# A change to a kernel

A Trainium2 kernel in raw Bass. Each change is traced through the code before it is run; then its result is given, and at the end why.

## The inputs

From the reference program:

~~~python
D_MODEL = 1024
BATCH = 1
SEQ = 512
DEPTH = 1
POOL_WINDOWS = (2, 4, 8, 16)
N_POOL_GROUPS = len(POOL_WINDOWS)
POOL_GROUP = D_MODEL // 8
POOL_WIDTH = POOL_GROUP * N_POOL_GROUPS
HEAD_DIM = 64
N_HEADS = D_MODEL // HEAD_DIM
N_KV_GROUPS = 2
HEADS_PER_GROUP = N_HEADS // N_KV_GROUPS
ATTN_WIDTH = N_HEADS * HEAD_DIM
N_NSA_BRANCHES = 3
KV_WIDTH = N_NSA_BRANCHES * 2 * N_KV_GROUPS * HEAD_DIM
CMP_BLOCK = 32
CMP_STRIDE = 16
CMP_HIDDEN = 128
SLC_BLOCK = 64
SLC_TOP_N = 8
WINDOW = 512
Q_BLOCK = 32
ROPE_THETA = 10000.0
SCALE = HEAD_DIM ** -0.5
FORCE_BONUS = 1000.0
NEG_INF = -1e30
N_MERGE = 2
OFF_Q = POOL_WIDTH
OFF_KV = OFF_Q + ATTN_WIDTH
OFF_NSA_G = OFF_KV + KV_WIDTH
OFF_MERGE_G = OFF_NSA_G + N_NSA_BRANCHES * N_HEADS
IN_WIDTH = OFF_MERGE_G + N_MERGE * D_MODEL
D_FF = 2752
CONV_WIDTH = 3
EPS = 1e-6
DEPTH_2 = 2
DA_HEADS = 8
DA_HEAD_DIM = 64
DA_WIDTH = DA_HEADS * 2 * DA_HEAD_DIM
SSD_WIDTH = D_MODEL
SSD_HEAD_DIM = 64
SSD_GROUPS = 2
SSD_STATE = 128
def setup_inputs(seed=0):
    out = dict(first_inputs(seed))
    for name, value in second_inputs(seed + 1).items():
        if name != "x":
            out[name + "_2"] = value
    return out
def setup_inputs(seed=0):
    import zlib
    import numpy as np
    out = dict(_drawn_inputs(seed))
    spreads = {}
    factors = {'q_norm_w': 8.0,
     'k_norm_w': 8.0,
     'cmp_b1': 8.0,
     'conv_b': 3.392,
     'norm_a_2': 3.36,
     'conv_b_a_2': 4.269,
     'ssd_norm_a_2': 5.769,
     'lambda_q1_a_2': 5.325,
     'lambda_k1_a_2': 8.0,
     'subln_a_2': 8.0,
     'norm_c_2': 8.0,
     'b_in_c_2': 6.68,
     'sinks_c_2': 21.776,
     'final_norm_2': 7.983,
     'd_skip_a_2': 8.0}
    for name, (base, spread) in spreads.items():
        noise = np.random.default_rng([zlib.crc32(name.encode()), seed]).standard_normal(out[name].shape)
        drawn = base * np.exp(spread * noise) if base else spread * noise
        out[name] = __import__('jax').numpy.asarray(drawn.astype(out[name].dtype))
    for name, factor in factors.items():
        out[name] = (out[name] * factor).astype(out[name].dtype)
    return out
~~~

## The kernel

This version passes the check below. Parts that the changes do not touch are left out, as marked.

~~~python
from contextlib import ExitStack
import numpy as np
import concourse.bass as bass
from concourse import mybir
F32 = mybir.dt.float32
F32R = mybir.dt.float32r
ACT = mybir.ActivationFunctionType
ALU = mybir.AluOpType
AX = mybir.AxisListType.X
P = 128
S = 512
D = 1024
# ... lines 13 to 15 left out
NEG = -1e30
# ... lines 17 to 33 left out
SSD_H = 16
CH = S // P
# ... lines 36 to 50 left out
def pack_params(a):
# ... lines 52 to 67 left out
        return np.concatenate([v, v], axis=0)
# ... lines 69 to 76 left out
        "convw_g": np.concatenate([tiles(cw[t, :DFF]) for t in range(3)], axis=1),
        "convw_v": np.concatenate([value_tiles(cw[t, DFF:]) for t in range(3)], axis=1),
        "convb_g": tiles(cb[:DFF]), "convb_v": value_tiles(cb[DFF:]),
        "norm_a": tiles(a["norm_a_2"]),
        "conv_a": np.concatenate([tiles(a["conv_w_a_2"][0, t]) for t in range(4)], axis=1),
        "convb_a": tiles(a["conv_b_a_2"]),
        "dt_bias": rows(a["dt_bias_a_2"].T), "a_log": rows(a["a_log_a_2"].T),
        "d_skip": tiles(np.repeat(a["d_skip_a_2"][0], HD)),
        "ssd_norm": tiles(a["ssd_norm_a_2"]),
        "lam": rows(np.stack([a["lambda_q1_a_2"][0], a["lambda_k1_a_2"][0],
                              a["lambda_q2_a_2"][0], a["lambda_k2_a_2"][0]], axis=1)),
        "subln": tiles(a["subln_a_2"]), "norm_c": tiles(a["norm_c_2"]),
        "b_q": tiles(b_in[:1024]), "b_k": tiles(b_in[1024:1152]), "b_v": tiles(b_in[1152:1280]), "b_g": tiles(b_in[OFF_G_C:]),
        "sinks": np.tile(a["sinks_c_2"][0][None, :], (P, 1)),
        "final": tiles(a["final_norm_2"]),
    }
# ... lines 93 to 99 stand in the diff
    CCOL[_n] = _o
    _o += _c
NCON = _o
def make_consts():
    f = np.float32
    i = np.arange(P)
    freqs = (f(10000.0) ** (-np.arange(32, dtype=f) / f(32))).astype(f)
    ang = (np.arange(S, dtype=f)[:, None] * freqs[None, :]).astype(f)
    cos = np.cos(ang.astype(np.float64)).T
    sin = np.sin(ang.astype(np.float64)).T
    perm = np.zeros((P, P), f)
    for j in range(P):
        perm[j ^ 32, j] = 1.0
    t = np.arange(S).reshape(TT, P).T
    end = np.arange(NCMP) * CMP_STRIDE + CMP_BLOCK - 1
    ok = end[None, None, :] <= t[:, :, None]
    rc = np.zeros((P, 4, 16), f)
    for g, w in enumerate(POOL_WINDOWS):
        rc[:, g, :] = 1.0 / np.minimum(np.arange(16) + 1, w)
    sel = np.zeros((P, SSD_H, P), f)
    selp = np.zeros((P, 8, P), f)
    for h in range(SSD_H):
        sel[h, h, :] = 1.0
        selp[h, h // 2, 64 * (h % 2):64 * (h % 2) + 64] = 1.0
    c = np.arange(512)
    rel = (c[None, :] - 384) - i[:, None]
    c2 = np.arange(256)
    rel2 = (c2[None, :] - 128) - i[:, None]
    got = {
        "ident": np.eye(P), "ones": np.ones((P, P)), "eps1": np.full((P, 1), EPS1), "eps2": np.full((P, 1), EPS2),
        "halves": (i[:, None] // 64 == np.arange(2)[None, :]).astype(f),
        "maskc": np.where(ok, 0.0, NEG).reshape(P, -1), "keepc": ok.reshape(P, -1).astype(f),
        "cos": np.concatenate([cos] * 4), "sin": np.concatenate([-sin, sin] * 2),
# ... lines 133 to 139 stand in the diff
    return np.ascontiguousarray(np.concatenate([got[n] for n, _ in CONSTS], axis=1), dtype=f)
WEIGHTS = ["w_in", "pool_w", "cmp_w1", "cmp_w2", "w_pool_br", "w_attn_br", "w_o", "w_up", "w_down",
           "w_in_a_2", "w_out_a_2", "w_in_c_2", "w_out_c_2"]
AHEAD = 2
TOTAL_ITEMS = 112
def two_blocks(nc, x, par, con, fin, w, out):
    ctx = ExitStack()
    K = 1024
    base = nc.sbuf_base
    base += -base % 64
    room = nc.sbuf_usable_end - base
    def at(name, offset, shape, dt=F32):
        size = 4 * int(np.prod(shape))
        assert offset + size <= room, (name, offset + size, room)
        return nc.alloc_sbuf_tensor_at(name, [P] + list(shape), dt, offset=base + offset)
    def sem(name):
        return ctx.enter_context(nc.semaphore(name))
    W_RAW, W_HI, W_LO, X_AT, H_HI, H_LO, Y, PAR_AT, CON_AT = (0, 16 * K, 32 * K, 48 * K, 64 * K, 80 * K, 96 * K,
# ... lines 158 to 169 left out
    identr = at("identr", CON_AT + 1024, [128], F32R)
# ... lines 171 to 174 left out
    def pcol_at(name, t, rows=P):
        return parm[0:rows, bass.ds(PCOL[name] + t, 1)]
    bank = [ctx.enter_context(nc.psum_tensor(f"bank{i}", [P, S], F32)) for i in range(8)]
# ... lines 178 to 259 left out
    got_con, got_wrow = sem("got_con"), sem("got_wrow")
# ... lines 261 to 296 left out
    class HalfNorm:
# ... lines 298 to 409 left out
        def spread(self, pe, h):
            pe.wait_ge(n_inv, self.c["inv"] + 2 * h + 2)
            out = bank[(self.a, self.b)[h] + 1]
            for t in range(2 * h, 2 * h + 2):
                mm = pe.transpose(out[:, P * t:P * t + P], rrn[:, t:t + 1].to_broadcast([P, P]), ident[:, :])
# ... lines 415 to 444 left out
    SM = Y + 84 * K + 512
# ... lines 446 to 451 left out
    rtx = at("rtx", SM + 928, [TT])
    rrx = at("rrx", SM + 1568, [TT])
    kcb = at("kcb", SM + 960, [2, 64])
    nm = at("nm", SM + 1472, [2, TT])
    sm = at("sm", SM + 1504, [2, TT])
    rs = at("rs", SM + 896, [2, TT])
    gel = at("gel", SM + 1600, [2, 2, NCMP])
    w2d = at("w2d", SM + 2112, [128])
    w2v = at("w2v", SM + 2624, [64])
    caus = at("caus", SM + 1536, [S])
    oh = at("oh", Y + 32 * K, [KT, S], F32R)
    ol = at("ol", Y, [KT, S], F32R)
    pct = at("pct", SC_AT, [4, S])
    pr = at("pr", SC_AT + 8 * K, [2, 1280])
    vc = at("vc", SC_AT + 18 * K, [2, 4, HD])
    sc_all = at("sc_all", Y, [4 * S])
# ... lines 468 to 474 stand in the diff
                                                sem("r_norm"), sem("r_done"))
    vcz_ready, v_high, v_low, g_gate = sem("vcz_ready"), sem("v_high"), sem("v_low"), sem("g_gate")
    kd_high, kd_low, q_hi, q_lo = sem("kd_high"), sem("kd_low"), sem("q_hi"), sem("q_lo")
    c_win, c_mm, c_gelu, c_out, c_pad = sem("c_win"), sem("c_mm"), sem("c_gelu"), sem("c_out"), sem("c_pad")
    c_cell, c_soft, c_p, c_turn = sem("c_cell"), sem("c_soft"), sem("c_p"), sem("c_turn")
    ROPE = 16 * 9
    r_swap = [sem("r_swap0"), sem("r_swap1")]
    def roped(n):
        return kr[:, n, :] if n < 3 else qt[:, n - 3, :]
    def rope_in(act, n, src, weight):
        p = n % 2
        if n >= 2:
            act.wait_ge(r_done, n - 1)
        act.activation(kw[:, p, :], src, ACT.Copy, scale=weight)
        act.activation(sq[:, p, :], src, ACT.Square).then_inc(r_z, 1)
    def rope_mm(pe, n):
# ... lines 491 to 509 left out
    def wide(act, n):
# ... lines 511 to 513 left out
        act.activation(rwide[:, n % 2, :, :].rearrange("p t (h d) -> p t h d", h=2),
                       rq[:, 8 * n:8 * n + 8].rearrange("p (t h) -> p t h", h=2).unsqueeze(3)
                       .to_broadcast([P, TT, 2, HD]), ACT.Copy).then_inc(r_wide, 1)
# ... lines 517 to 553 left out
    def cmp_in(dve, j, src):
        dve.wait_ge(c_cell, 2 * j + 1)
        dve.wait_ge(c_pad, 3)
        for i in range(TT):
            ins = dve.tensor_tensor(sc[j][:, i, :, 0:NCMP],
                                    src[:, P * i:P * i + P].rearrange("p (h n) -> p h n", n=32)[:, :, 0:NCMP],
                                    mc[:, i:i + 1, :].to_broadcast([P, 4, NCMP]), ALU.add)
        dch(dve, ins)
        dve.sem_inc(c_cell, 1)
    def cmp_sub(dve, j):
        dch(dve, dve.tensor_reduce(cmx[:, :], cmp_cells(j), AX, ALU.max))
        dve.tensor_tensor(cmp_cells(j), cmp_cells(j), cmx[:, :].unsqueeze(2).to_broadcast([P, 16, NCMP]),
# ... lines 566 to 577 left out
    def cmp_prob(dve, j):
        flat_crs = crs[:, :, :].rearrange("p t h -> p (t h)")
        dch(dve, dve.tensor_tensor(cmp_cells(j), cmp_cells(j), flat_crs.unsqueeze(2).to_broadcast([P, 16, NCMP]),
                                   ALU.mult))
        head = sc[j][:, 0, :, 0:NCMP]
        dve.tensor_tensor(head, head, keep[:, 0:1, :].to_broadcast([P, 4, NCMP]), ALU.mult).then_inc(c_p, 1)
# ... lines 584 to 586 left out
    def block1_front():
# ... lines 588 to 592 left out
        def _(sp):
# ... lines 594 to 604 left out
            for dst, name in ((cosr, "cos"), (sinr, "sin"), (halves, "halves"), (ones, "ones")):
                n = dst.shape[1]
                sp.dma_start(dst[:, :], con[:, CCOL[name]:CCOL[name] + n]).then_inc(got_rope, 16)
            for dst, name in ((mc, "maskc"), (keep, "keepc")):
                sp.dma_start(dst[:, :, :], con[:, CCOL[name]:CCOL[name] + TT * NCMP].rearrange(
# ... lines 610 to 625 left out
        def _(pe):
# ... lines 627 to 635 left out
            pe.wait_ge(got_con, CON_K)
# ... lines 637 to 678 left out
            for n in range(KT):
# ... lines 680 to 697 left out
                if n == 1:
# ... lines 699 to 701 left out
                    for a in range(2):
# ... lines 703 to 705 left out
                        mm.then_inc(c_mm, 1)
                if n == 2:
# ... lines 708 to 713 left out
                    mm.then_inc(c_mm, 1)
# ... lines 715 to 723 left out
        def _(act):
            act.dma_start(ident[:, :], con[:, CCOL["ident"]:CCOL["ident"] + 128]).then_inc(got_con, 16)
            act.dma_start(parm[:, :], par).then_inc(got_con, 16)
# ... lines 727 to 734 left out
            act.wait_ge(got_con, CON_K)
            act.activation(identr[:, :], ident[:, :], ACT.Copy)
# ... lines 737 to 796 left out
            for n in range(KT):
                if n == 2:
                    act.wait_ge(c_mm, 2)
# ... lines 800 to 815 left out
        def _(dve):
# ... lines 817 to 877 left out
            for n in range(1, KT):
                if n == 3:
                    dve.wait_ge(c_mm, 3)
# ... lines 881 to 900 left out
        def _(pool):
# ... lines 902 to 910 left out
            pool.wait_ge(c_mm, 2)
            pool.memset(sc_all[:, :], 0.0).then_inc(c_pad, 1)
            for n in range(5, 11):
                rope_swap(pool, n)
                if n == 8:
                    pool.wait_ge(c_mm, 3)
                    pool.memset(caus[:, 0:S - P], 0.0).then_inc(c_pad, 1)
    def windows(eng, a, own=None):
        src = kr[:, 0, :] if a == 0 else vcz[:, :]
        m = src.rearrange("p (m b) -> p b m", b=CMP_STRIDE)
        for half in range(2):
            for odd in range(2):
                for g in range(2):
                    rows, to = slice(HD * g, HD * g + HD), slice(HD * odd, HD * odd + HD)
                    c0 = PCOL["pos"] + 32 * a + 16 * half + odd
                    ins = eng.tensor_tensor(win[to, a, 8 * half:8 * half + 8, NCMP * g:NCMP * g + NCMP],
                                            m[rows, odd::2, half:half + NCMP],
                                            parm[rows, c0:c0 + 15:2].unsqueeze(2).to_broadcast([HD, 8, NCMP]),
# ... lines 929 to 956 left out
    p_pad, p_mean, p_landed, g_landed = sem("p_pad"), sem("p_mean"), sem("p_landed"), sem("g_landed")
    gch = Chain("pool_own")
    PIECES = 4 * (PV_T + GATE_T)
    def block1_attention():
# ... lines 961 to 963 left out
        TURN_AT = {1: 1, 5: 2, 8: 3}
        def done_pieces(u):
            return sum(SHARE[v % len(SHARE)] for v in range(min(u + 1, UNITS)))
        assert done_pieces(UNITS) == PIECES
        def done_tiles(u):
            return done_pieces(u) // 4
        def drained_in(t):
            return min(u for u in range(UNITS + 2) if done_tiles(u - 1) > t)
        def queries_low(eng, p, own):
            eng.wait_ge(q_hi, p + 1)
            for e in range(2):
                rows, other = slice(HD * e, HD * e + HD), slice(HD - HD * e, P - HD * e)
                own(eng, eng.tensor_tensor(qs[other, p % 2, e, :], qt[rows, p, :],
                                           qs[rows, p % 2, e, :].bitcast(F32), ALU.subtract))
            eng.sem_inc(q_lo, 1)
        @block.sync
# ... lines 980 to 987 stand in the diff
        @block.gpsimd
        def _(pool):
# ... lines 990 to 998 stand in the diff
                    if (drained_in(t - 1) if t else -1) <= 4 * p - 3 < drained_in(t):
                        queries_low(pool, p, gch)
            for g, wd in enumerate(POOL_WINDOWS):
                queries_due(g)
                pool.wait_ge(drained, m0 + g + 1)
                if g:
                    pool.wait_ge(spilled, 16 * g)
                src, step, flip = pu, 1, 0
                while step < wd:
                    to = pa[:, flip, :]
                    gch(pool, pool.tensor_tensor(to[:, 16:16 + S], src[:, 16:16 + S], src[:, 16 - step:16 + S - step],
                                                 ALU.add))
                    src, step, flip = to, 2 * step, 1 - flip
                pool.tensor_tensor(stage[:, 0:16], src[:, 16:32], rc[:, g, :], ALU.mult)
                gch(pool, pool.tensor_scalar(stage[:, 16:S], src[:, 32:16 + S], 1.0 / wd, 1.0, ALU.mult, ALU.mult))
                gch(pool, pool.tensor_tensor(stage[:, :], stage[:, :], pu[:, 16:16 + S], ALU.subtract))
# ... lines 1015 to 1185 left out
        def _(dve):
            def maxima(u, rows):
                if u >= 2 and rows[0] == 0:
                    dve.wait_ge(p_exp, 4 * (u - 1))
                for i in rows:
                    dve.wait_ge(s_done, 4 * u + i + 1)
                    masked_least(dve, score_rows(i), caus[:, S - P * (i + 1):S], 1.0,
# ... lines 1193 to 1201 left out
                    part = pr[:, u % 2, POFF[i]:POFF[i] + P * (i + 1)]
                    dve.tensor_scalar(part, part, rs[:, u % 2, i:i + 1], None, ALU.mult).then_inc(p_scaled, 1)
            def low(u, n):
                dve.wait_ge(t_high, 3 * u + n + 1)
                for src, to in turned(n):
                    ins = dve.tensor_tensor(ptl[to], src, pth[to].bitcast(F32), ALU.subtract)
                ins.then_inc(t_low, 1)
            def out_sum(h):
                rows = slice(HD * (h % 2), HD * (h % 2) + HD)
                dve.wait_ge(o_half, h + 1)
                dve.tensor_tensor(osum[rows, :], bank[6][0:HD, :], osum[rows, :], ALU.add).then_inc(o_out, 1)
            def out_low(p):
                if p == 3:
                    dve.wait_ge(p_mean, PV_T)
                if p == NH // 2 - 1:
                    dve.wait_ge(spilled, 16 * (PV_T + GATE_T))
# ... lines 1218 to 1224 stand in the diff
            rope_out(dve, 10)
            maxima(0, range(TT))
            scale_r(dve, 10)
            cmp_in(dve, 3, bank[5])
            scaled(0)
            split_lo(dve, n0 + 1)
            for u in range(UNITS + 2):
                if 1 <= u <= UNITS:
                    low(u - 1, 0)
                    low(u - 1, 1)
                if u + 1 < UNITS:
                    maxima(u + 1, range(2))
                if u % 2 and u >= 3:
                    out_sum((u - 3) // 2)
                if u + 1 < UNITS:
                    maxima(u + 1, range(2, TT - 1))
# ... lines 1241 to 1274 left out
    def block1_merge():
# ... lines 1276 to 1287 left out
        def _(pool):
# ... lines 1289 to 1295 left out
            pool.dma_start(pm[:, :, :], aside[0:PV_T].rearrange("t p n -> p t n")).then_inc(p_landed, 16)
            pool.dma_start(pw[:, :, :], w["pool_w"].rearrange("g c d -> c g d")).then_inc(p_landed, 16)
            pool.wait_ge(pv_done, UNITS)
            gates(0)
            for i in range(1, MI):
                pool.wait_ge(g_full, AHEAD + 4 * i)
                gates(i)
        @block.tensor
        def _(pe):
            for i in range(MI):
                c = 4 * (i % 2)
                a, b = n0 + 2 * i, n0 + 2 * i + 1
                if i == 0:
                    pe.wait_ge(p_exp, 4 * UNITS)
                elif i > 1:
                    pe.wait_ge(g_pool, AHEAD + 2 * (i - 1))
                item_ready(pe, a)
                if i == 0:
                    for k in range(KT):
                        pe.wait_ge(o_low, k + 1)
                        if k == 5:
                            pe.wait_ge(p_landed, 48)
                            pe.wait_ge(t_low, 3 * UNITS)
                            for g in range(4):
                                if g == 2:
                                    pe.wait_ge(o_out, NH)
                                    pe.wait_ge(drained, m0)
                                pe.matmul(bank[4 + g][:, :], pw[:, g, :], pm[:, g, :], start=True, stop=True) \
                                    .then_inc(p_mm, 1)
                        for t in range(2):
                            mm = passes(pe, bank[c + t][:, :], (whi[:, a % 2, k, P * t:P * t + P],
                                                                wlo[:, a % 2, k, P * t:P * t + P]),
                                        (oh[:, k, :], ol[:, k, :]), k == 0, k == KT - 1)
                            if k == KT - 1:
                                mm.then_inc(tiles, 1)
                else:
                    for t in range(2):
                        tile_of(pe, a, t, bank[c + t][:, :], (oh, ol)).then_inc(tiles, 1)
                item_ready(pe, b)
                pe.wait_ge(p_out, 4)
                if i >= 2:
# ... lines 1337 to 1496 left out
        def gate(act, j, f, rows=slice(0, P), to=slice(0, P)):
            act.wait_ge(f_conv, 4 * f + 2)
            act.activation(cg[to, j, :], cg[rows, j, :], ACT.Silu).then_inc(f_silu, 1)
        def product(dve, j, f, rows=slice(0, P)):
# ... lines 1501 to 1504 left out
        def high(act, j, f, rows=slice(0, P)):
# ... lines 1506 to 1555 left out
    def ffn_down(weight, eps_col):
# ... lines 1557 to 1562 left out
        def _(sp):
            with sp.Fori(0, MI // 2) as i:
                for c in range(2):
                    for part in range(PER):
# ... lines 1567 to 1572 left out
                        else:
                            pr_ = [(s[:, 0:FT - 16, :], v[:, 16:FT, cols]),
                                   (s[:, FT - 16, :], mat[FT * P:DFF, cols].unsqueeze(0).to_broadcast([2, FREST, IC]))]
# ... lines 1576 to 1753 left out
    def diff_values():
# ... lines 1755 to 1782 left out
        def _(act):
            act.wait_ge(drained, m0)
            act.dma_start(dist[:, :], con[:, CCOL["dist"]:CCOL["dist"] + S]).then_inc(got_con, 16)
# ... lines 1786 to 1804 left out
    def diff_attention(m1):
# ... lines 1806 to 1922 left out
        def _(dve):
# ... lines 1924 to 1946 left out
            dve.wait_ge(got_con, CON2)
# ... lines 1948 to 1958 left out
                    split_lo(dve, n0 + h // 2 + 1)
            split_lo(dve, n0 + 5)
        return q0, lambda pe: values(pe, DA_H - 1), lambda act: out_head(act, DA_H - 1)
    xbc = at("xbc", Y + 64 * K, [12, S])
    xtok = at("xtok", Y + 32 * K, [CH, D])
    btok = at("btok", Y + 48 * K, [CH, 2, P])
    cbt = at("cbt", Y + 52 * K, [2, S])
    xpad = at("xpad", Y + 56 * K, [2, 2, CH, P])
    sqa = at("sqa", Y + 80 * K, [3, S])
    cx = at("cx", SC_AT, [2, S])
    daf = at("daf", SC_AT + 4 * K, [S])
    spx = at("spx", SC_AT + 6 * K, [S])
    dtf = at("dtf", SC_AT + 8 * K, [S])
    csf = at("csf", SC_AT + 10 * K, [S])
    prevt = at("prevt", SC_AT, [CH - 1, D])
    xdec = at("xdec", SC_AT + 12 * K, [2, S])
# ... lines 1975 to 1987 stand in the diff
    zc = at("zc", Y + 8 * K, [S])
    eb = at("eb", Y + 10 * K, [S])
    sqb = at("sqb", Y + 4 * K, [2, S])
    selp = at("selp", Y + 16 * K, [8, P], F32R)
    mtt = at("mtt", Y + 24 * K, [2, S])
    yo = at("yo", Y + 28 * K, [S])
    sz = at("sz", Y + 30 * K, [S])
    ssb = [at("ssb0", Y + 14 * K, [S]), at("ssb1", Y + 48 * K, [S])]
    b_id, b_conv, b_silu = sem("b_id"), sem("b_conv"), sem("b_silu")
    dt_a, cs_done, cs_t, cs_tok, cl_mm, cl_exp = (
        sem("dt_a"), sem("cs_done"), sem("cs_t"), sem("cs_tok"), sem("cl_mm"),
# ... lines 1999 to 2005 stand in the diff
    def ssd_inputs(q0, last_values, last_head):
        n0, m0 = new_items(7), new_tiles(13)
        mat = w["w_in_a_2"]
        v = mat.rearrange("(k p) n -> p k n", p=P)
        @block.sync
        def _(sp):
            with sp.Fori(0, 3) as i:
                for j in range(2):
                    load_item(sp, n0 + j, i, full_item(n0 + j, mat, 0, OFF_XBC + IC * j + 2 * IC * i))
            b = n0 + 6
            s_ = wraw[:, b % 2]
            load_item(sp, b, 0, [(s_[:, 0:4, 0:SSD_H], v[:, 0:4, OFF_DT:OFF_DT + SSD_H]),
                                 (s_[:, 4:8, 0:SSD_H], v[:, 4:8, OFF_DT:OFF_DT + SSD_H])])
        @block.tensor
        def _(pe):
            def tile(t):
                if t % 2 == 0:
                    item_ready(pe, n0 + t // 2)
                pe.wait_ge(drained, m0 - 3 + t)
                tile_of(pe, n0 + t // 2, t % 2, bank[t % 4][:, :], H).then_inc(tiles, 1)
# ... lines 2026 to 2031 left out
            def widen(h):
                if h >= 3:
                    pe.wait_ge(e_prod, AHEAD + q0 + h - 2)
                spread(pe, bank[5 + h % 3], lambda t: rra[:, t, h:h + 1].to_broadcast([P, P])).then_inc(a_spread, 1)
# ... lines 2036 to 2066 left out
            for k in range(KT):
                for part in H:
                    mm = pe.matmul(bank[4][0:LO + SSD_H, :], whi[:, (n0 + 6) % 2, k, 0:LO + SSD_H], part[:, k, :],
# ... lines 2070 to 2072 left out
        def _(act):
# ... lines 2074 to 2081 left out
                act.activation(xbc[:, t, :], cx[:, t % 2, :], ACT.Silu).then_inc(b_silu, 1)
            def gate(h):
                act.activation(sga[:, h, :], sga[:, h, :], ACT.Silu).then_inc(e_silu, 1)
            def square(h):
                if h >= 3:
                    act.wait_ge(a_used, h - 2)
                act.activation(sqa[:, h % 3, :], q2[:, h, :], ACT.Square).then_inc(a_sq, 1)
            def high(h):
                act.wait_ge(e_prod, AHEAD + q0 + h + 1)
                act.activation(ah[:, h, :], q2[:, h, :], ACT.Copy).then_inc(e_high, 1)
            act.wait_ge(t_done, T2 + STEPS)
            act.wait_ge(o2_out, DA_H - 1)
            act.wait_ge(drained, m0)
            ach(act, act.activation(pick[:, :], ident[:, 0:SSD_H], ACT.Copy))
            act.activation(pick[LO:LO + SSD_H, :], ident[LO:LO + SSD_H, LO:LO + SSD_H], ACT.Copy)
            for h in range(3):
# ... lines 2098 to 2104 stand in the diff
            gate(4)
            first_tap(1)
            channel(0)
            split_hi(act, n0 + 2)
            for h in range(3, 6):
                square(h)
            first_tap(2)
            channel(1)
            for h in range(5, DA_H):
                gate(h)
            first_tap(3)
            channel(2)
            split_hi(act, n0 + 3)
            square(6)
            square(7)
            first_tap(4)
# ... lines 2121 to 2151 left out
            ach(act, act.activation(spx[0:SSD_H, :], daf[0:SSD_H, :], ACT.Abs))
            ach(act, act.activation(spx[0:SSD_H, :], spx[0:SSD_H, :], ACT.Exp, scale=-1.0))
            ach(act, act.activation(spx[0:SSD_H, :], spx[0:SSD_H, :], ACT.Ln, bias=ones[0:SSD_H, 0:1]))
            act.activation(na[0:SSD_H, :], pcol("a_log", rows=SSD_H), ACT.Exp).then_inc(dt_a, 1)
            split_hi(act, n0 + 8)
        @block.vector
        def _(dve):
# ... lines 2159 to 2222 left out
            dve.tensor_tensor(whi[:, dt, :, LO:LO + SSD_H], wraw[:, dt, :, 0:SSD_H],
                              whi[:, dt, :, 0:SSD_H].bitcast(F32), ALU.subtract).then_inc(w_lo_done, 1)
# ... lines 2225 to 2233 left out
            dch(dve, dve.tensor_scalar(daf[0:SSD_H, :], bank[4][0:SSD_H, :], pcol("dt_bias", rows=SSD_H), None,
                                       ALU.add))
            dve.tensor_tensor(daf[0:SSD_H, :], bank[4][LO:LO + SSD_H, :], daf[0:SSD_H, :], ALU.add).then_inc(drained, 1)
            split_lo(dve, n0 + 8)
            dve.wait_ge(dt_a, 1)
            dch(dve, dve.scalar_tensor_tensor(out=dtf[0:SSD_H, :], in0=daf[0:SSD_H, :], scalar=0.0,
                                              in1=spx[0:SSD_H, :], op0=ALU.max, op1=ALU.add))
            dch(dve, dve.tensor_scalar(daf[0:SSD_H, :], dtf[0:SSD_H, :], na[0:SSD_H, :], -1.0, ALU.mult, ALU.mult))
            for c in range(CH):
                cs = slice(P * c, P * c + P)
                ins = dve.tensor_tensor_scan(csf[0:SSD_H, cs], ones[0:SSD_H, :], daf[0:SSD_H, cs], 0.0,
# ... lines 2245 to 2248 left out
    def residual_states(ready):
# ... lines 2250 to 2260 left out
        def _(pe):
            def tile(t):
                if t % 2 == 0:
                    item_ready(pe, n0 + t // 2)
                if t >= 2:
                    pe.wait_ge(drained, m0 + t - 1)
                tile_of(pe, n0 + t // 2, t % 2, bank[PROJ_A[t]][:, :], (ah, al), ready=ready if t == 0 else None) \
                    .then_inc(tiles, 1)
            def turn(t):
                if t >= 3:
                    pe.wait_ge(x_tok, t - 2)
                for c in range(CH):
# ... lines 2273 to 2289 left out
            for g in range(2):
                for c in range(CH):
# ... lines 2292 to 2298 left out
            for c in range(CH):
                cs = slice(P * c, P * c + P)
                pe.transpose(bank[4][:, SSD_H * c:SSD_H * c + SSD_H], csf[0:SSD_H, cs], ident[0:SSD_H, 0:SSD_H])
                mm = pe.transpose(bank[4][:, 64 + SSD_H * c:64 + SSD_H * c + SSD_H], dtf[0:SSD_H, cs],
                                  ident[0:SSD_H, 0:SSD_H])
# ... lines 2304 to 2307 left out
            pe.matmul(bank[4][:, 128:192], ident[:, P - 1:P].to_broadcast([P, P]),
                      cst[:, :, :].rearrange("p c h -> p (c h)"), start=True, stop=True).then_inc(cl_mm, 1)
            tile(4)
            pe.wait_ge(x_tok, 10)
            pe.wait_ge(cb_done, 2)
            state(0)
            state(1)
            tile(5)
            state(2)
            state(3)
            tile(6)
            state(4)
            state(5)
            tile(7)
        @block.scalar
        def _(act):
            def token_rows(t):
                act.wait_ge(x_t, t + 1)
                src = bank[5 + t % 3][:, :].rearrange("p (c n) -> p c n", c=CH)
                dst = xtok[:, :, P * t:P * t + P] if t < 8 else btok[:, :, t - 8, :]
# ... lines 2328 to 2334 stand in the diff
            act.wait_ge(cs_done, 1)
            act.activation(cshl[0:SSD_H, :], csf[0:SSD_H, :], ACT.Copy).then_inc(cs_hi, 1)
            for t in range(3, 6):
                token_rows(t)
            split_hi(act, n0 + 2)
            for t in range(6, 9):
                token_rows(t)
            split_hi(act, n0 + 3)
            token_rows(9)
            act.wait_ge(st_w, 1)
            act.activation(dec[:, :, :], bank[4][:, 128:192].rearrange("p (c h) -> p c h", c=CH), ACT.Exp) \
                .then_inc(cl_exp, 1)
            ach(act, act.activation(wdec[:, :, :], wdec[:, :, :], ACT.Exp))
            act.sem_inc(cl_exp, 1)
            split_hi(act, n0 + 4)
            split_hi(act, n0 + 5)
        @block.vector
        def _(dve):
# ... lines 2353 to 2356 left out
            def weighted(n):
# ... lines 2358 to 2361 left out
                dve.tensor_tensor(hv(xdec[:, n % 2, :]), hv(xtok[:, c, gs_]),
                                  wdec[:, c, 8 * g:8 * g + 8].unsqueeze(2).to_broadcast([P, 8, HD]), ALU.mult) \
                    .then_inc(st_w, 1)
            def passed(n):
                c, g = n // 2, n % 2
                gs_ = slice(512 * g, 512 * g + 512)
                dve.wait_ge(st_mm, n + 1)
                if c:
                    dve.wait_ge(st_done, n - 1)
                    dch(dve, dve.tensor_tensor(hv(prevt[:, c, gs_]), hv(prevt[:, c - 1, gs_]),
                                               dec[:, c, 8 * g:8 * g + 8].unsqueeze(2).to_broadcast([P, 8, HD]),
                                               ALU.mult))
                    dve.tensor_tensor(prevt[:, c, gs_], prevt[:, c, gs_], bank[2 + g][:, :], ALU.add) \
                        .then_inc(st_done, 1)
                else:
                    dve.tensor_copy(prevt[:, 0, gs_], bank[2 + g][:, :]).then_inc(st_done, 1)
            add(0)
            dve.wait_ge(cs_hi, 1)
            dve.tensor_tensor(cshl[LO:LO + SSD_H, :], csf[0:SSD_H, :], cshl[0:SSD_H, :].bitcast(F32),
                              ALU.subtract).then_inc(cs_lo, 1)
# ... lines 2382 to 2388 stand in the diff
            t4 = lambda a: bank[4][:, a:a + 64].rearrange("p (c h) -> p c h", c=CH)
            dve.tensor_copy(cst[:, :, :], t4(0))
            dve.tensor_copy(dtt[:, :, :], t4(64))
            dch(dve, dve.tensor_scalar(ncst[:, :, :], t4(0), -1.0, None, ALU.mult))
            dve.sem_inc(cs_tok, 1)
            add(3)
            split_lo(dve, n0 + 3)
            dve.wait_ge(cl_mm, 1)
            dch(dve, dve.tensor_tensor(wdec[:, :, :], t4(128), ncst[:, :, :], ALU.add))
            dve.sem_inc(st_w, 1)
            dve.wait_ge(cl_exp, 2)
            dch(dve, dve.tensor_tensor(wdec[:, :, :], wdec[:, :, :], dtt[:, :, :], ALU.mult))
            dve.wait_ge(x_tok, 8)
            weighted(0)
            weighted(1)
            add(4)
# ... lines 2405 to 2420 left out
    rtb = at("rtb", S3 + 1792, [2, TT])
    rrb = at("rrb", S3 + 1824, [2, TT])
    hfb = at("hfb", SC_AT + 14 * K, [2, S])
    z_silu, z_prod, z_sq, z_add, z_sum, z_inv, z_spread, z_full, z_high, z_low = (
        sem(n_) for n_ in ("z_silu", "z_prod", "z_sq", "z_add", "z_sum", "z_inv", "z_spread", "z_full",
                           "z_high", "z_low"))
    def ssd_core():
        n0, m0 = new_items(4), new_tiles(KT)
        @block.sync
        def _(sp):
            with sp.Fori(0, 2) as i:
                for j in range(2):
                    load_item(sp, n0 + j, i, full_item(n0 + j, w["w_in_a_2"], 0, OFF_Z + IC * j + 2 * IC * i))
        @block.tensor
        def _(pe):
            def sums(t):
                if t:
# ... lines 2438 to 2446 stand in the diff
                pe.wait_ge(m_done, 2 * t + 2)
                pe.wait_ge(xp_done, 2 * t + 2)
                if t >= 2:
                    pe.wait_ge(y_out, t - 1)
                a, b = bank[4 + t % 2], bank[6 + t % 2]
                for c in range(CH):
                    cs = slice(P * c, P * c + P)
                    for e in range(2):
                        pe.matmul(a[:, cs], xpad[:, t % 2, e, c, :], mtt[:, e, cs], start=(e == 0), stop=(e == 1))
                for c in range(1, CH):
                    cs = slice(P * c, P * c + P)
                    mm = pe.matmul(b[:, cs], prevt[:, c - 1, P * t:P * t + P], xbc[:, 10 + t // 4, cs],
                                   start=True, stop=True)
                mm.then_inc(y_mm, 1)
            def group_sums(g):
                pe.wait_ge(z_add, 4 * g + 4)
# ... lines 2463 to 2466 left out
            def group_spread(g):
                pe.wait_ge(z_inv, 2 * g + 2)
                spread(pe, bank[6 + g], lambda t: rrb[:, g, t:t + 1].to_broadcast([P, P])).then_inc(z_spread, 1)
            pe.wait_ge(cs_lo, 1)
# ... lines 2471 to 2488 left out
        def _(act):
# ... lines 2490 to 2495 left out
                act.wait_ge(z_sum, g + 1)
                act.activation(rtb[:, g, :], bank[4][:, TT * g:TT * g + TT], ACT.Sqrt, bias=eps[:, 1:2],
                               scale=2.0 / D).then_inc(z_inv, 1)
            def high(k):
                act.wait_ge(z_full, k + 1)
                act.activation(bh[:, k, :], hfb[:, k % 2, :], ACT.Copy).then_inc(z_high, 1)
            act.wait_ge(st_done, 6)
            act.activation(selq[:, :].rearrange("p (e n) -> p e n", e=2),
                           pick[:, 0:2].bitcast(F32).unsqueeze(2).to_broadcast([P, 2, HD]), ACT.Copy).then_inc(s_pick, 1)
            act.wait_ge(tiles, 2 * n0)
            for e in range(2):
                act.activation(selp[:, :, HD * e:HD * e + HD],
                               pick[:, e:SSD_H:2].bitcast(F32).unsqueeze(2).to_broadcast([P, 8, HD]),
                               ACT.Copy).then_inc(s_pick, 1)
            for t in range(8):
                act.wait_ge(cs_mm, t + 1)
# ... lines 2512 to 2517 stand in the diff
                                       bias=ncst[:, c, 2 * t + e:2 * t + e + 1]).then_inc(cs_exp, 1)
                if t:
                    act.wait_ge(y_out, t)
                act.activation(eb[:, :], bank[2][:, :], ACT.Exp).then_inc(cs_exp, 1)
                act.wait_ge(tiles, 2 * n0 + t + 1)
                if t >= 2:
                    act.wait_ge(z_prod, t - 1)
                if t % 2 == 0:
                    act.activation(zc[:, :], bank[3][:, :], ACT.Copy).then_inc(drained, 1)
                    if t:
                        square(t - 2)
                        square(t - 1)
                    continue
                act.activation(sz[:, :], bank[3][:, :], ACT.Silu).then_inc(drained, 1)
                act.wait_ge(drained, m0 + t)
                act.activation(zc[:, :], zc[:, :], ACT.Silu).then_inc(z_silu, 1)
# ... lines 2534 to 2538 left out
            high(0)
            root(1)
            for k in range(1, KT):
                high(k)
                if k == 4:
                    split_hi(act, n0 + 5)
        @block.gpsimd
        def _(pool):
            pool.wait_ge(cs_tok, 1)
            pool.wait_ge(x_tok, 8)
            for t in range(8):
                if t >= 2:
                    pool.wait_ge(y_mm, t - 1)
                for e in range(2):
                    h = 2 * t + e
                    pool.tensor_tensor(xpad[:, t % 2, e, :, HD * e:HD * e + HD], xtok[:, :, HD * h:HD * h + HD],
# ... lines 2555 to 2560 stand in the diff
                    if t:
                        dve.wait_ge(y_mm, t)
                    dve.tensor_tensor(mtt[:, e, :], lm[:, e, :], cbt[:, t // 4, :], ALU.mult).then_inc(m_done, 1)
            def combine(t):
                dve.wait_ge(y_mm, t + 1)
                dve.wait_ge(cs_exp, 9 * t + 9)
                a, b = bank[4 + t % 2], bank[6 + t % 2]
                if t:
                    dve.wait_ge(y_out, t)
                dve.tensor_tensor(yo[:, P:S], b[:, P:S], eb[:, P:S], ALU.mult)
                dch(dve, dve.scalar_tensor_tensor(out=xbc[:, t, :], in0=xbc[:, t, :], scalar=pcol("d_skip", t),
                                                  in1=a[:, :], op0=ALU.mult, op1=ALU.add))
                dve.tensor_tensor(xbc[:, t, P:S], xbc[:, t, P:S], yo[:, P:S], ALU.add).then_inc(y_out, 1)
            def add(t):
                g = t // 4
                dve.wait_ge(z_sq, t + 1)
# ... lines 2577 to 2582 left out
                if t % 2:
                    dve.wait_ge(drained, m0 + t + 1)
                else:
                    dve.wait_ge(z_silu, t // 2 + 1)
                dve.wait_ge(y_out, t + 1)
                dve.tensor_tensor(xbc[:, t, :], xbc[:, t, :], (sz if t % 2 else zc)[:, :], ALU.mult) \
                    .then_inc(z_prod, 1)
            def inverse(g):
                dve.wait_ge(z_inv, 2 * g + 1)
                dve.reciprocal(rrb[:, g, :], rtb[:, g, :]).then_inc(z_inv, 1)
            def full(k):
                dve.wait_ge(z_spread, k // 4 + 1)
                if k >= 2:
                    dve.wait_ge(z_low, k - 1)
                dve.scalar_tensor_tensor(out=hfb[:, k % 2, :], in0=xbc[:, k, :], scalar=pcol("ssd_norm", k),
                                         in1=bank[6 + k // 4][:, :], op0=ALU.mult, op1=ALU.mult).then_inc(z_full, 1)
            def low(k):
# ... lines 2600 to 2607 stand in the diff
                        add(t - 1)
                    combine(t)
                else:
                    prod(t - 1)
                    combine(t)
                    prod(t)
                    if t < 7:
                        split_lo(dve, n0 + 2 + t // 2)
            inverse(0)
            add(6)
            full(0)
            add(7)
            full(1)
            low(0)
            inverse(1)
            low(1)
            for k in range(2, KT):
# ... lines 2625 to 2654 left out
    def window_kv():
        n0, m0 = new_items(1), new_tiles(2)
        @block.sync
        def _(sp):
            load_item(sp, n0, 0, full_item(n0, w["w_in_c_2"], 0, OFF_KV_C))
            sp.wait_ge(z_low, KT)
            sp.dma_start(dist3[:, :], con[:, CCOL["dist2"]:CCOL["dist2"] + 256]).then_inc(got_con, 16)
# ... lines 2662 to 2690 left out
    def window_attention():
# ... lines 2692 to 2699 left out
        def _(sp):
            for j in range(2):
                load_item(sp, b0 + j, 0, full_item(b0 + j, w["w_in_c_2"], 0, 2 * IC + IC * j))
            sp.dma_start(wrow[:, :], fin.to_broadcast([P, D])).then_inc(got_wrow, 16)
# ... lines 2704 to 2707 left out
        def _(pool):
# ... lines 2709 to 2716 left out
            pool.wait_ge(got_con, CON4)
# ... lines 2718 to 2968 left out
    def final_rows(mat, rhs, ready):
# ... lines 2970 to 3050 left out
        def _(dve):
# ... lines 3052 to 3062 left out
            def row(n):
# ... lines 3064 to 3066 left out
                dve.tensor_tensor(orow[:, t0:t1, P * k:P * k + P], src,
                                  wrow[:, P * k:P * k + P].unsqueeze(1).to_broadcast([P, t1 - t0, P]),
# ... lines 3069 to 3120 left out
def kernel(**inputs):
# ... lines 3122 to 3124 left out
    arrays = {"x": np.asarray(inputs["x"])[0], "par": pack_params(inputs), "con": make_consts(),
# ... lines 3126 to 3135 left out
~~~

## The check

Each version is built for the chip and then run in the instruction-level simulator with its race detector on. The run must end, and the outputs must be finite and agree with the reference within bounds. A version can fail by a data race, a semaphore race, a deadlock, NaN or inf, wrong values, a read of memory that it has not written, or a refusal by the build. The simulator fills memory that was never written with NaN and refuses most reads of bytes that still belong to an earlier tile. The race detector takes semaphore waits and drains, with what follows from them, as order. Queue order serves between TensorE's matmuls and transposes, except in the row-tile case below; on another engine it does not order a compute instruction's write after an earlier compute instruction's read, whatever the distance. It also counts as data races, when nothing orders them, two engines on one PSUM bank and 32-partition quadrant, reads included; two matmuls from different row tiles of one tiling mode into one bank and quadrant; and two Pool instructions in which different Q7 cores both read or both write the same 16 partitions, the cores being counted from each operand's start partition. A wait on an engine's compute instruction covers its earlier compute instructions. Most reads of SBUF or PSUM bytes last written under another tensor's name are refused, padding included.

## Change 1, to the kernel above

~~~diff
--- before.py
+++ after.py
@@ -93,7 +93,7 @@
     return np.ascontiguousarray(np.concatenate([got[n] for n, _ in PARAMS], axis=1), dtype=f)
 CONSTS = [("ident", 128), ("ones", 128), ("eps1", 1), ("eps2", 1), ("halves", 2), ("maskc", 4 * NCMP), ("keepc", 4 * NCMP),
           ("cos", 512), ("sin", 512), ("perm", 128), ("blk", 128),
-          ("causal", 128), ("rcnt", 4 * 16), ("causal_t", 512), ("sel", SSD_H * 128), ("selp", 8 * 128),
+          ("causal", 128), ("rcnt", 4 * 16), ("causal_t", 128), ("sel", SSD_H * 128), ("selp", 8 * 128),
           ("dist", 512), ("dist2", 256)]
 CCOL, _o = {}, 0
 for _n, _c in CONSTS:
@@ -133,7 +133,7 @@
         "perm": perm, "blk": (i[:, None] // 64 == i[None, :] // 64).astype(f),
         "causal": np.where(i[None, :] <= i[:, None], 0.0, NEG),
         "rcnt": rc.reshape(P, -1),
-        "causal_t": np.tile(np.where(i[None, :] >= i[:, None], 0.0, NEG), (1, 4)),
+        "causal_t": (i[None, :] >= i[:, None]).astype(f),
         "sel": sel.reshape(P, -1), "selp": selp.reshape(P, -1),
         "dist": np.where(rel <= 0, rel, NEG), "dist2": np.where((rel2 <= 0) & (rel2 > -WIN2), rel2, NEG),
     }
@@ -468,7 +468,6 @@
     sc = [at(f"sc{j}", Y + 2 * K * (3, 0, 1, 2)[j], [TT, 4, 32]) for j in range(4)]
     got_x = [sem(f"got_x{t}") for t in range(TT)]
     got_rope, got_cmp, w_first = sem("got_rope"), sem("got_cmp"), sem("w_first")
-    got_caus = sem("got_caus")
     x_root, x_norm, x_turned, x_high, x_low = sem("x_root"), sem("x_norm"), sem("x_turned"), sem("x_high"), sem("x_low")
     xt_turned, xt_done = sem("xt_turned"), sem("xt_done")
     r_z, r_mm, r_inv, r_wide, r_norm, r_done = (sem("r_z"), sem("r_mm"), sem("r_inv"), sem("r_wide"),
@@ -980,8 +979,6 @@
         def _(sp):
             for j in range(2):
                 load_item(sp, n0 + j, 0, full_item(n0 + j, w["w_in"], 0, IC * j))
-            sp.wait_ge(c_mm, 3)
-            sp.dma_start(caus[:, S - P:S], con[:, CCOL["causal"]:CCOL["causal"] + P]).then_inc(got_caus, 16)
             with sp.Fori(0, KT // 2) as i:
                 for j in range(2):
                     load_item(sp, n0 + 2 + j, i, full_item(n0 + 2 + j, w["w_in"], 0, OFF_MG + IC * j + 2 * IC * i))
@@ -990,9 +987,11 @@
             pool.wait_ge(c_turn, 2)
             pool.dma_start(rc[:, :, :], con[:, CCOL["rcnt"]:CCOL["rcnt"] + 64].rearrange(
                 "p (g n) -> p g n", g=4)).then_inc(p_landed, 16)
+            pool.wait_ge(c_mm, 3)
+            pool.dma_start(caus[:, S - P:S], con[:, CCOL["causal"]:CCOL["causal"] + P]).then_inc(p_landed, 16)
             pool.memset(pa[:, :, 0:16], 0.0)
             pool.memset(pu[:, 0:16], 0.0).then_inc(p_pad, 1)
-            pool.wait_ge(p_landed, 16)
+            pool.wait_ge(p_landed, 32)
             pool.wait_ge(p_pad, 1)
             def queries_due(t):
                 for p in range(1, NH // 2):
@@ -1218,7 +1217,7 @@
                 dve.wait_ge(o_high, p + 1)
                 dve.tensor_tensor(ol[:, p, :], osum[:, :], oh[:, p, :].bitcast(F32), ALU.subtract).then_inc(o_low, 1)
             queries_low(dve, 0, dch)
-            dve.wait_ge(got_caus, 16)
+            dve.wait_ge(p_landed, 32)
             dve.wait_ge(c_pad, 4)
             cmp_in(dve, 2, bank[7])
             scale_r(dve, 9)
@@ -1975,13 +1974,13 @@
     lm = at("lm", SC_AT + 12 * K, [2, S])
     cshl = at("cshl", SC_AT + 16 * K, [S], F32R)
     S3 = SC_AT + 18 * K
-    cautf = at("cautf", S3, [P])
+    landed_t = at("landed_t", S3, [P])
     cst = at("cst", S3, [CH, SSD_H])
     dtt = at("dtt", S3 + 256, [CH, SSD_H])
     ncst = at("ncst", S3 + 512, [CH, SSD_H])
     dec = at("dec", S3 + 768, [CH, SSD_H])
     wdec = at("wdec", S3 + 1024, [CH, SSD_H])
-    caut = at("caut", S3 + 1280, [P], F32R)
+    keep_t = at("keep_t", S3 + 1280, [P])
     selq = at("selq", S3 + 768, [P], F32R)
     na = at("na", S3 + 1856, [1])
     pick = at("pick", S3 + 1888, [SSD_H], F32R)
@@ -1999,7 +1998,7 @@
         sem("cl_exp"))
     x_t, x_tok, st_w, st_mm, st_done, cb_mm, cb_done = (
         sem("x_t"), sem("x_tok"), sem("st_w"), sem("st_mm"), sem("st_done"), sem("cb_mm"), sem("cb_done"))
-    cs_hi, cs_lo, s_pick = sem("cs_hi"), sem("cs_lo"), sem("s_pick")
+    cs_hi, cs_lo, s_pick, cs_cut = sem("cs_hi"), sem("cs_lo"), sem("s_pick"), sem("cs_cut")
     cs_mm, cs_exp, m_done, xp_done, y_mm, y_out = (sem("cs_mm"), sem("cs_exp"), sem("m_done"), sem("xp_done"),
                                                    sem("y_mm"), sem("y_out"))
     LO = 32
@@ -2098,7 +2097,7 @@
                 gate(h)
                 square(h)
             act.wait_ge(tiles, 2 * n0 + 1)
-            act.dma_start(cautf[:, :], con[:, CCOL["causal_t"]:CCOL["causal_t"] + P]).then_inc(got_con, 16)
+            act.dma_start(landed_t[:, :], con[:, CCOL["causal_t"]:CCOL["causal_t"] + P]).then_inc(got_con, 16)
             first_tap(0)
             last_head(act)
             gate(3)
@@ -2328,7 +2327,7 @@
                 act.activation(dst, src, ACT.Copy).then_inc(x_tok, 1)
             act.wait_ge(ready[0], ready[1] + KT)
             act.wait_ge(got_con, CON3)
-            act.activation(caut[:, :], cautf[:, :], ACT.Copy)
+            act.activation(keep_t[:, :], landed_t[:, :], ACT.Copy)
             ach(act, act.activation(cshl[:, :], ident[:, 0:1].to_broadcast([P, S]), ACT.Copy, scale=0.0))
             for t in range(3):
                 token_rows(t)
@@ -2382,7 +2381,11 @@
             add(1)
             for g in range(2):
                 dve.wait_ge(cb_mm, g + 1)
-                dve.tensor_copy(cbt[:, g, :], bank[2 + g][:, :]).then_inc(cb_done, 1)
+                if g == 0:
+                    dve.wait_ge(x_tok, 1)
+                dve.tensor_tensor(cbt[:, g, :].rearrange("p (c n) -> p c n", c=CH),
+                                  bank[2 + g][:, :].rearrange("p (c n) -> p c n", c=CH),
+                                  keep_t[:, :].unsqueeze(1).to_broadcast([P, CH, P]), ALU.mult).then_inc(cb_done, 1)
             split_lo(dve, n0 + 2)
             add(2)
             dve.wait_ge(cs_t, 1)
@@ -2438,9 +2441,7 @@
                     pe.wait_ge(cs_exp, 9 * t)
                 for e in range(2):
                     pe.matmul(bank[e][:, :], pick[:, 2 * t + e:2 * t + e + 1].to_broadcast([P, P]), cshl[:, :],
-                              start=True, stop=False)
-                    pe.matmul(bank[e][:, :].rearrange("p (c n) -> p c n", c=CH), identr[:, :],
-                              caut[:, :].unsqueeze(1).to_broadcast([P, CH, P]), start=False, stop=True)
+                              start=True, stop=True)
                 pe.wait_ge(s_pick, 3 if t else 1)
                 pe.matmul(bank[2][:, :], selp[:, t, :] if t else selq[:, :], cshl[:, :], start=True, stop=True).then_inc(cs_mm, 1)
             def outputs(t):
@@ -2512,6 +2513,7 @@
                 if t:
                     act.wait_ge(m_done, 2 * t)
                 for e in range(2):
+                    act.wait_ge(cs_cut, 2 * t + e + 1)
                     for c in range(CH):
                         cs = slice(P * c, P * c + P)
                         act.activation(lm[:, e, cs], bank[e][:, cs], ACT.Exp,
@@ -2555,6 +2557,12 @@
                                        dtt[:, :, h:h + 1].to_broadcast([P, CH, HD]), ALU.mult).then_inc(xp_done, 1)
         @block.vector
         def _(dve):
+            def cut(t):
+                dve.wait_ge(cs_mm, t + 1)
+                for e in range(2):
+                    rows = bank[e][:, :].rearrange("p (c n) -> p c n", c=CH)
+                    h = 2 * t + e
+                    dve.tensor_tensor(rows, rows, cst[:, :, h:h + 1].to_broadcast([P, CH, P]), ALU.min).then_inc(cs_cut, 1)
             def masked(t):
                 for e in range(2):
                     dve.wait_ge(cs_exp, 9 * t + 4 * e + 4)
@@ -2600,8 +2608,11 @@
                 dve.wait_ge(z_high, k + 1)
                 dve.tensor_tensor(bl[:, k, :], hfb[:, k % 2, :], bh[:, k, :].bitcast(F32),
                                   ALU.subtract).then_inc(z_low, 1)
+            cut(0)
             for t in range(8):
                 masked(t)
+                if t + 1 < 8:
+                    cut(t + 1)
                 if t % 2 == 0:
                     if t:
                         add(t - 2)
~~~

### Trace

1. The hunks in order.
 - CONSTS: `causal_t` goes from 512 to 128 columns. make_consts: it becomes a 0/1 keep mask.
 - Semaphores: `got_caus` is dropped.
 - block1_attention, sync: the wait `c_mm, 3` and the `caus[:, S - P:S]` DMA are removed.
 - block1_attention, gpsimd: both are added there. The DMA increments `p_landed` by 16, and the pool wait becomes 32.
 - block1_attention, vector: the wait on `got_caus, 16` becomes `p_landed, 32`.
 - SSD tensors: `cautf`/`caut` become `landed_t` (S3, 512 bytes) and `keep_t` (S3+1280, 512 bytes, F32). `cs_cut` is a new semaphore.
 - ssd_inputs and residual_states: the DMA and the copy are renamed. `cbt` is now the product of bank 2+g and `keep_t`.
 - ssd_core: the mask matmul into bank[e] is removed. Vector `cut(t)` takes the minimum of bank[e] and `cst` in place. ScalarE waits on `cs_cut`.

2. Table widths. CCOL is summed from CONSTS, and `causal_t` is built [128, 128], which matches its 128 columns. The only printed load of it takes P columns, so it fits exactly.

3. Mask values. Is the orientation kept? The removed matmul with the identity stationary added caut[p, n] to bank[e][p, c n]; the multiply puts keep_t[p, n] on cbt[p, c n], keeping n >= p. In lm, entries with n < p become exp(min(cs_n, cs_p) - cs_p). The cumulative sum falls, because daf is -(dt * exp(a_log)), so for n < p the minimum is cs_p and exp gives about 1, which cbt then zeroes. For n >= p the minimum is cs_n up to rounding. Values agree and stay finite.

4. keep_t bytes. `act.activation(keep_t[:, :], landed_t[:, :], ACT.Copy)` follows `act.wait_ge(got_con, CON3)`. Vector reads keep_t after `cs_hi, 1` and `x_tok, 1`. ScalarE issues the cs_hi increment after the keep_t copy and after three token rows, and a wait on an engine's compute instruction covers its earlier compute instructions. landed_t shares S3 with cst and dtt, but cst is written by Vector after that same cs_hi wait, hence after landed_t was read. The `cbt` product has one PSUM input and one SBUF input, and the Trainium skill's PSUM page allows Vector at most one PSUM tensor input. This place holds.

5. cut, ordering. `dve.wait_ge(cs_mm, t + 1)` follows the bank[2] matmul, the last of that group, so both bank[e] matmuls have completed. ScalarE reads bank[e] after `cs_cut, 2 * t + e + 1`: for t=0 values 1, 2; t=3 values 7, 8; t=7 values 15, 16. Vector may be on bank 1 while ScalarE reads bank 0, which are different banks. PE overwrites bank[e] for t+1 after `cs_exp, 9 * t`, taken at t+1, so after all nine exps, which follow both cuts. cst was written before the dch on ncst and lies in S3..S3+256, outside selq (from S3+768). The output is fp32 in PSUM, legal for Vector.

6. cut, deadlock. Could `cut(t + 1)` inside trip t stall? It needs cs_mm at t+2, hence cs_exp at 9(t+1), whose last exp of t waits on `y_out, t`, that is combine(t-1), issued in trip t-1. With t=0 no y_out is needed; with t=4, y_out 4 comes from trips 0 to 3; with t=6, y_out 6 from trips 0 to 5. If PE issues outputs(t) first, it needs m_done 2t+2, which masked(t) gives before the cut, and y_out t-1. The z drain of t needs z_prod t-1, and prods 0..t-2 are done by trip t at the latest. The PE main loop's lines are left out, but none of these printed waits closes a cycle.

7. caus load. Pool had already waited `c_mm, 3` in block1_front, and its memset covers caus[:, 0:S-P], disjoint from the DMA's columns. The DMA now follows `pool.wait_ge(c_turn, 2)`, and Vector waits for it before maxima(0). Does c_turn reach 2 without that Vector progress? The increments of c_turn are left out, so nothing is concluded from them.

8. p_landed counts, the moved name. Increments in the printed lines, before: rc 16; in block1_merge, `pool.dma_start(pm[:, :, :], ...).then_inc(p_landed, 16)` and `pool.dma_start(pw[:, :, :], ...).then_inc(p_landed, 16)`; total 16 + 16 + 16 = 48. After: rc 16, caus 16, pm 16, pw 16; total 64. Within attention the wait of 32 is exact: only rc and caus can be in flight, and both must be complete. Vector's `p_landed, 32` is satisfied by the same pair.

9. The reader in block1_merge. PE, at i == 0 and k == 5, has `pe.wait_ge(p_landed, 48)` before `pe.matmul(bank[4 + g][:, :], pw[:, g, :], pm[:, g, :], ...)`. No hunk touches this line. Before, 48 was the whole sum, so it meant rc, pm and pw landed. Now the base is 32 before pm is issued, so 48 needs only 16 more out of pm's 16 and pw's 16. Those may come wholly from pm, wholly from pw, or mixed from single engines of both.

10. Does something else order PE after both DMAs? The waits beside it are `o_low, k + 1`, `t_low, 3 * UNITS`, `o_out, NH` and `drained, m0`; none is an increment of these two DMAs. Pool issues them and then waits `pv_done, UNITS`, which is not a completion of them either. The g_pool waits come only for i > 1. The Trainium skill's DMA page says that two in-flight DMAs sharing a semaphore can satisfy a wait before one of them has landed, and that DMAs on one queue are not ordered in completion. So the suspicion stands: different increments can meet the 48.

11. Consequence on the machine. With pm landed and pw part way, the matmul reads pw bytes still being written, which is a data race following the ambiguous wait. The ambiguous wait itself comes first: the PE instruction waiting for 48 precedes the matmul, and the ambiguity exists on every schedule in which both DMAs are outstanding without other order, which the code always permits.

12. Weighing. The SSD mask change holds in the printed lines. The c_turn question rests on left-out lines and remains a lesser doubt. The stale 48 against a new total of 64 is visible, and block1_merge runs before any SSD code. The forecast is a failure at the `p_landed` wait, reported as a semaphore race, with the unordered read of pm or pw as the alternative report.

Verdict before the run: it fails with a semaphore race (chance of passing: 6 in 100).

### Result

The version failed with a semaphore race.

~~~text
SemaphoreRace: PE (I-5273) waits for semaphore $174 p_landed >= 48, which can be met by Pool (I-5218) (incremented it to 48) and also by Pool (I-5219) (incremented it to 64): on hardware the wait may pass after either.
~~~

## Trying a fix

Step 9 found it: the message's PE wait is `pe.wait_ge(p_landed, 48)`, and Pool's I-5218 and I-5219, reaching 48 and 64, are the `pm` and `pw` loads. The moved `caus` load raised the base to 32, so this wait must ask for 64.

~~~diff
--- before.py
+++ after.py
@@ -1314,5 +1314,5 @@
                         pe.wait_ge(o_low, k + 1)
                         if k == 5:
-                            pe.wait_ge(p_landed, 48)
+                            pe.wait_ge(p_landed, 64)
                             pe.wait_ge(t_low, 3 * UNITS)
                             for g in range(4):
~~~

Four printed loads give `p_landed` exactly 64, so the wait now needs both `pm` and `pw` complete and stays reachable. The waits for 32 remain exact, since Pool passes its own before issuing the later pair. The risk is a second fault that this one hid: the in-place minimum in `cut`, its place before `combine(t)`, or its rounding, with the loop's left-out lines unread. The printed waits close no cycle, so passing is likely. Chance of passing: 89 in 100.

The patched version passed the check.

With 64 the patched version passed, so no second fault hid behind the wait, and neither `cut` nor the `c_turn` wait deadlocks in the simulator; it was not run on a chip. The patch cures the fault: PE now waits for all four loads. It gives up nothing of the change. It restores the order that the original 48 gave for `rc`, `pm` and `pw`; the `caus` load that 64 also counts is one that Pool has already waited for before it issues `pm` and `pw`. The printed lines show no other wait on `p_landed` to mend.

## Why change 1 failed

A count on a semaphore shared by DMAs in flight together proves that all have landed only when it needs every increment. The rule comes from the message and from the Trainium skill's page "DMA: Bandwidth & Descriptors". Before the change, PE's 48 was the full total, so it needed `rc`, `pm` and `pw` complete. A chip could be harmed by the stale count as well, since the matmuls could read `pw` or `pm` bytes not yet landed; not run.

The trace in hindsight. Steps 8 to 10 decided it: the recount from 48 to 64, the untouched PE wait, and the search for another order. These steps hold.

Step 7 left `c_turn` open because its increments are left out. Step 6 rested in part on PE lines left out. The patched version passed, so in the simulator neither deadlock occurs, and the mask, the in-place minimum and the `keep_t` product meet the check there. On a chip these are not run. The lesser doubt of step 12 is not a second fault.

To carry over. When a DMA is moved onto a semaphore that already counts others, re-total its increments and check every wait on that name, including those in later blocks that the diff does not show. A wait that once equalled the full sum and is left unchanged can become ambiguous when the last DMAs that it counted are in flight together.
